# A change to a kernel

A Trainium2 kernel in raw Bass. Each change is traced through the code before it is run; then its result is given, and at the end why.

## The inputs

From the reference program:

~~~python
D_MODEL = 1024
BATCH = 1
SEQ = 128
DEPTH = 2
DEC_BATCH = 1
DEC_SEQ = 512
PAST_LEN = 128
GRID_W = 64
BLOCK = 128
A_HEADS = 8
A_KV_HEADS = 2
A_HEAD_DIM = 64
WINDOW = 128
B_HEADS = 4
B_DK = 128
B_DV = 128
CHUNK = 64
SHORT_CONV = 3
C_HEADS = 8
C_Q_LORA = 384
C_KV_LORA = 256
C_NOPE = 128
C_ROPE = 64
C_V = 128
D_FF = 2816
FFN_CONV = 3
ROPE_BASE = 10000.0
EPS = 1e-6
N_MOD = 6
A_Q = A_HEADS * A_HEAD_DIM
A_KV = A_KV_HEADS * A_HEAD_DIM
B_QK = B_HEADS * B_DK
B_VW = B_HEADS * B_DV
B_CONV_CH = 2 * B_QK + B_VW
EVEN_IN = A_Q + 2 * A_KV + B_CONV_CH + B_VW + 4 * B_HEADS
EVEN_OUT = A_Q + B_VW
ODD_IN = C_Q_LORA + C_KV_LORA + C_ROPE
kernel_name = "hybrid_diffusion_prefix_trunk_step"
~~~

The reference program's inputs, by name, type and shape:

~~~text
x_prompt: float32 [1, 128, 1024]
x_sample: float32 [1, 512, 1024]
cache_attn_k: float32 [1, 1, 128, 2, 64]
cache_attn_v: float32 [1, 1, 128, 2, 64]
state_delta_fwd: float32 [1, 1, 4, 128, 128]
state_delta_bwd: float32 [1, 1, 4, 128, 128]
cache_mla_ckv: float32 [1, 1, 128, 256]
cache_mla_kpe: float32 [1, 1, 128, 64]
c: float32 [1, 1024]
c_ctx: float32 [1024]
w_mod: float32 [2, 1024, 6144]
b_mod: float32 [2, 6144]
norm_pre: float32 [2, 2, 1024]
norm_post: float32 [2, 2, 1024]
ffn_w_up: float32 [2, 1024, 5632]
ffn_conv: float32 [2, 3, 5632]
ffn_w_down: float32 [2, 2816, 1024]
ev_w_in: float32 [1, 1024, 2832]
ev_conv: float32 [1, 3, 1536]
ev_a_log: float32 [1, 2, 4]
ev_dt_bias: float32 [1, 2, 4]
ev_sink: float32 [1, 8]
ev_out_norm: float32 [1, 128]
ev_w_out: float32 [1, 1024, 1024]
od_w_in: float32 [1, 1024, 704]
od_q_norm: float32 [1, 384]
od_kv_norm: float32 [1, 256]
od_w_q_up: float32 [1, 384, 1536]
od_w_kv_up: float32 [1, 256, 2048]
od_w_out: float32 [1, 1024, 1024]
~~~

## The kernel

This version passes the check below. Parts that the changes do not touch are left out, as marked.

~~~python
from contextlib import ExitStack
import numpy as np
import concourse.bass as bass
from concourse import mybir
ALU = mybir.AluOpType
ACT = mybir.ActivationFunctionType
AX_X = mybir.AxisListType.X
F32 = mybir.dt.float32
F32R = mybir.dt.float32r
P = 128
D = 1024
KD = D // P
PROMPT, SAMPLE, PAST = 128, 512, 128
P0, S0 = 1, 130
TW = 644
# ... lines 16 to 20 left out
A_HEADS, A_HD = 8, 64
A_Q, A_KV = 512, 128
B_HEADS = 4
C_HEADS, C_Q, C_KV, C_NOPE, C_ROPE, C_V = 8, 384, 256, 128, 64, 128
D_FF = 2816
FCH = D_FF // P
FH = FCH // 2
# ... lines 28 to 31 left out
V_C, V_PRE, V_POST, V_ECONV, V_QN, V_KVN, V_ON = 0, 16, 48, 80, 116, 119, 121
V_FCONV, V_BMOD = 128, 392
(C_ID, C_ONES, C_SWAP, C_TRIU, C_TRIL) = range(5)
C_AMASK, C_COS, C_SIN = 5, 9, 13
# ... lines 36 to 39 left out
N_CONST = C_LEVEL + LEVELS
# ... lines 41 to 81 left out
def build(nc, a, outs):
    BL = block_table()
    N0_EVEN_IN, N0_EVEN_OUT, N0_FFN0 = 0, 23, 31
# ... lines 85 to 93 left out
    def S(name):
        if name not in sems:
            sems[name] = stack.enter_context(nc.semaphore(name))
        return sems[name]
# ... lines 98 to 102 left out
        before = NORMS[:[name for name, _, _ in NORMS].index(tag)]
# ... lines 104 to 131 left out
    def place(name, shape, off, dt=F32):
        return nc.alloc_sbuf_tensor_at(name, [P] + shape, dt, offset=BASE + 4 * off)
# ... lines 134 to 136 left out
    R_F = region(KD * TW)
    R_RAW = region(2 * KMAX * P)
    R_W = region(4 * KMAX * P)
    R_CONST = region(17 * P)
# ... lines 141 to 146 left out
    R_T = region(6 * al(TW))
    R_A = region((NT + 3) * P + 16 + SAMPLE)
# ... lines 149 to 158 left out
    CT = place("consts", [N_CONST, P], R_CONST)
    VC = place("vec_cols", [512], R_VC)
    MOD = [place(f"mod{l}", [96], R_MOD + 96 * l) for l in range(2)]
# ... lines 162 to 176 left out
    MROW0 = place("mod_first_rows", [512], R_T + 1024)
    VR = [place(f"vec_rows{b}", [P], R_T + P * b) for b in range(4)]
# ... lines 179 to 185 left out
    KTOK = place("k_tok", [NT, 4, P], R_F)
    VTOK = place("v_tok", [NT, 4, P], R_F + NT * 4 * P)
    gate_at = [R_T + 5 * al(TW)]
    def gate(name, n):
        o = gate_at[0]
        gate_at[0] += al(n)
        assert gate_at[0] <= R_T + 6 * al(TW)
# ... lines 193 to 220 left out
    RB = [blocks(f"r_blocks{c}", R_T + 512 * c) for c in range(2)]
    DB = [blocks(f"a_blocks{c}", R_T + 512 * c + 256) for c in range(2)]
    KL = [hslot(f"k_state{c}", 9 * c + 8) for c in range(2)]
    ST = [hslot(f"state{c}", 18 + c) for c in range(2)]
    OD = place("o_delta", [4, TW], R_G + 14 * TW)
    MSLOTS = 4
    MW = [place(f"w_mod_raw{s}", [2 * D], R_RAW + s * 2 * D) for s in range(MSLOTS)]
    MROUNDS = 5
    MPARTS = KD * MROUNDS
# ... lines 230 to 236 stand in the diff
    CTXK = place("k_ctx_cols", [PAST], R_T + 1024)
    AV = place("v_attn_tok", [NT + 1, P], R_A)
    AKC = place("k_ctx_rows", [P], R_A + (NT + 1) * P)
    AKO = place("k_out_rows", [P], R_A + (NT + 2) * P)
    SNK = place("sink_b", [8], R_A + (NT + 3) * P)
    SNK8 = place("sink_scaled", [8], R_A + (NT + 3) * P + 8)
    ROTA = place("rotated_a", [SAMPLE], R_A + (NT + 3) * P + 16)
    ONSQ = [place(f"on_sq{s}", [TW], R_G + 6 * TW + s * al(TW)) for s in range(2)]
    ONRL = [place(f"on_rstd{s}", [TW], R_G + 6 * TW + (2 + s) * al(TW)) for s in range(2)]
# ... lines 246 to 265 left out
    CP = [place(f"c_probs{s}", [640], R_T + 640 * s) for s in range(2)]
    CPT = [place(f"c_probs_t{s}", [640], R_T + 1280 + 640 * s) for s in range(2)]
    CSM = place("c_small", [256], R_T + 2560)
    ROT = place("rotated", [512], R_T + 2816)
    PS = stack.enter_context(nc.psum_tensor("ps", [P, 8 * 512], F32))
    def bank(b, n=512, p=P):
        return PS[0:p, b * 512:b * 512 + n]
# ... lines 273 to 276 left out
    def const(c, n=1):
        return CT[:, c, :] if n == 1 else CT[:, c:c + n, :]
# ... lines 279 to 281 left out
    def before(n, by_vector):
        return sum((name in ("even_out", "down", "odd_out")) == by_vector for name, _ in BL[:n])
# ... lines 284 to 306 left out
    ATT = list(range(1, NT)) + [0]
    def att_local(t):
        return (128, 256) if t == 0 else (128 if t == 1 else 0, 384 if t == NT - 1 else 512)
    def att_tiles(t):
        if t == 0:
            return [(128, 0)]
        return ([(0, t - 1)] if t > 1 else []) + [(128, t), (256, NT)] + ([(384, t + 1)] if t < NT - 1 else [])
    def cols(m, s, odd):
        return m[:, :, :].rearrange("p h (b two s) -> p (h b) two s", two=2, s=s)[:, :, odd, :]
    BANK_A, BANK_B, BANK_C = (0, 3), (1, 4), (2, 5)
# ... lines 317 to 322 left out
    def compact1(k, off, b, h, s):
        c0 = k * 512 + off + 32 * h
        return PS[half(b), c0:c0 + 32].rearrange("p (b s) -> p b s", s=s)
    def level_const(k):
        return CT[:, C_LEVEL:, :].rearrange("p c n -> p (c n)")[:, B64 * k:B64 * k + B64].unsqueeze(1).broadcast_to([P, 4, B64])
    def b4(ap):
        return ap.rearrange("p (h c) -> p h c", c=B64)
    def per_head(m, g0):
        return m[:, g0:g0 + 4].unsqueeze(2).broadcast_to([P, 4, P])
    def mod_columns_of(i):
        return (i + 1) // 3, 2 * D * ((i + 1) % 3)
    ALLU = [(t, c + 4 * g2) for t in ATT for c in range(4) for g2 in range(2)]
    A_ROPE = (4, 0, 1, 2, 3)
    ON_AT = [4 + 8 * h for h in range(B_HEADS)]
    def on_head(u, step):
        return ON_AT.index(u - step) if u - step in ON_AT else None
    ODDU = [(h, t) for h in range(C_HEADS) for t in ATT]
    def c_turned(u):
        return sum(1 if t == 0 else 2 for _, t in ODDU[:u])
    def rope_bank(i):
        return 6 if i == 0 else 2 * (odd_blocks(2 * i)[2] % 2)
    def row(m, j):
        return m[:, j, :] if isinstance(j, int) else m[:, bass.ds(j, 1), :].rearrange("p o c -> p (o c)")
    def vcol(base, j):
        return VC[:, base + j:base + j + 1] if isinstance(j, int) else VC[:, bass.ds(j + base, 1)]
    def q4(ap):
        return ap.rearrange("p (h c) -> p h c", c=P)
    def gates(t):
# ... lines 351 to 364 stand in the diff
        act.wait_ge(S("c_pv"), u + 1)
        act.activation(Hh[:, h, TILES[t]:TILES[t] + P], COUT, ACT.Copy).then_inc(S("c_out_hi"), 1)
    with stack:
        block = stack.enter_context(nc.Block())
        @block.sync
        def _(sp):
            def raw_free(n):
                if not isinstance(n, int) or n >= 2:
                    sp.wait_ge(w_lo, n - 1)
            def load(n, src, slot=None, k=None):
# ... lines 375 to 377 left out
                sp.dma_start(RAW[slot][:, 0:k, 0:src.shape[-1]], src).then_inc(w_landed[slot], 16)
# ... lines 379 to 382 left out
            def rows(dst, r0, src):
                sp.dma_start(dst[r0:r0 + src.shape[0], :], src).then_inc(S("vec_landed"), 16)
            consts = a["consts"].rearrange("p (c n) -> p c n", n=P)
            sp.dma_start(CT[:, 0:C_LEVEL, :], consts[:, 0:C_LEVEL, :]).then_inc(S("consts_landed"), 16)
# ... lines 387 to 399 left out
            for t in range(NT):
                src = a["x_prompt"][0] if t == 0 else a["x_sample"][0, (t - 1) * P:t * P, :]
                sp.dma_start(XR[t][:, :], src).then_inc(S("x_landed"), 16)
# ... lines 403 to 405 left out
            for n in range(23):
                if n < E_AB:
                    load(n, ein_v[:, :, (6 + n) * P:(7 + n) * P])
                elif n == E_AB:
                    load(n, ein_v[:, :, 22 * P:22 * P + 16])
                    for dst, name in ((DTB, "ev_dt_bias"), (EAL, "ev_a_log")):
                        src = a[name][0].rearrange("(o d) h -> o (d h)", o=1).broadcast_to([P, 8])
                        sp.dma_start(dst[:, :], src).then_inc(S("side_landed"), 16)
# ... lines 414 to 418 left out
            sp.dma_start(CT[:, C_LEVEL:, :], consts[:, C_LEVEL:, :]).then_inc(S("consts_landed"), 16)
            sp.wait_ge(proj_done, N0_EVEN_IN + 23)
            for c, name in enumerate(("state_delta_fwd", "state_delta_bwd")):
                sp.dma_start(ST[c][:, :, :], a[name][0, 0].rearrange("h k v -> k h v")).then_inc(S("side_landed"), 16)
            sp.dma_start(AKC[:, :], a["cache_attn_k"][0, 0].rearrange("t g d -> t (g d)")).then_inc(S("attn_side_landed"), 16)
            sp.dma_start(AV[:, NT, :], a["cache_attn_v"][0, 0].rearrange("t g d -> t (g d)")).then_inc(S("attn_side_landed"), 16)
            sp.dma_start(SNK[:, :], a["ev_sink"].broadcast_to([P, 8])).then_inc(S("attn_side_landed"), 16)
            def mod_load(u):
                if u >= MSLOTS:
                    sp.wait_ge(S("mod_done"), KD + u - MSLOTS + 1)
# ... lines 429 to 437 left out
            sp.dma_start(new_v[0, 0].rearrange("t g d -> t (g d)"), AV[:, 0, :]).then_inc(S("out_written"), 16)
            sp.wait_ge(S("mod_done"), KD + MPARTS)
# ... lines 440 to 468 left out
            for h in range(C_HEADS):
                nr, nq, nk, nv = odd_blocks(h)
                c0 = h * (C_NOPE + C_ROPE)
                if h % 2 == 0:
                    c1 = c0 + C_NOPE
# ... lines 474 to 476 left out
                if h % 2 == 0:
                    raw_free(nv)
                    for x in range(2):
                        c1 = 2 * P * (h + x) + P
                        sp.dma_start(RAW[nv % 2][:, x:4:2, :], kvup_v[:, :, c1:c1 + P]).then_inc(w_landed[nv % 2], 16)
# ... lines 482 to 496 left out
        def _(pool):
# ... lines 498 to 505 left out
            pool.wait_ge(S("mod_done"), 4)
            zero_gaps(S("gpsimd_filled"), *H2)
            pool.wait_ge(S("x_turned"), 2 * NT)
            pool.wait_ge(S("mod_done"), KD)
# ... lines 510 to 517 left out
            for r in range(NT):
# ... lines 519 to 535 left out
                for c in range(2):
                    mask = CT[:, (C_TRIU, C_TRIL)[c]:(C_TRIU, C_TRIL)[c] + 1, :].broadcast_to([P, 4, P])
                    pool.tensor_tensor(DQ[c][:, :, :], DQ[c][:, :, :], mask, ALU.mult).then_inc(S("decay_masked"), 1)
# ... lines 539 to 569 left out
        def _(act):
            def hi(n, slot=None, k=None, landed=None):
                slot = n % 2 if slot is None else slot
                k = BL[n][1] if k is None else k
                act.wait_ge(w_landed[slot], landed_by(n) if landed is None else landed)
                if not isinstance(n, int) or n >= 2:
                    act.wait_ge(proj_done, n - 1)
                act.activation(WH[slot][:, 0:k, :], RAW[slot][:, 0:k, :], ACT.Copy).then_inc(w_hi, 1)
            def squares(tag, src, ready, count):
                for k in range(count):
# ... lines 580 to 582 left out
                    act.activation(SQ[k % 2][:, 0:TW], src(k), ACT.Square).then_inc(S("norm_sq"), 1)
# ... lines 584 to 586 left out
            def inverse_root(tag, features):
# ... lines 588 to 590 left out
                act.activation(RST[:, :], RST[:, :], ACT.Exp, scale=-0.5).then_inc(S("norm_rstd"), 1)
            def pre_norm(tag, l, i, ready, between=None):
# ... lines 593 to 601 left out
                for k in range(KD):
                    for q, c0, c1 in CONDS:
                        act.wait_ge(*of("scaled", tag, 2 * k + q + 1))
                        col = 2 * (3 * i * 8 + k) + q
                        act.activation(Hh[:, k, c0:c1], TN[k % 3][:, c0:c1], ACT.Identity,
                                       bias=MOD[l][:, col:col + 1]).then_inc(S("norm_hh"), 1)
# ... lines 608 to 621 left out
            act.activation(SCE[:, :], VC[:, 0:16], ACT.Exp, scale=-1.0).then_inc(S("exp_c"), 1)
            for t in range(NT):
                act.wait_ge(S("x_turned"), 2 * t + 1)
                act.activation(X[:, 0:4, TILES[t]:TILES[t] + P], bank(6).rearrange("p (k c) -> p k c", c=P),
                               ACT.Copy).then_inc(S("x_evac_a"), 1)
# ... lines 627 to 641 left out
            def l2_root(c):
# ... lines 643 to 645 left out
                act.activation(halves(RL[c % 2][:, :]), pair(4 + 2 * (c % 2)), ACT.Ln, bias=EPSC[:, 0:1]).then_inc(S("norm_ln"), 1)
                act.wait_ge(*of("ln", "l2", c + 1))
                act.activation(RL[c % 2][:, :], RL[c % 2][:, :], ACT.Exp, scale=-0.5).then_inc(S("norm_rstd"), 1)
                if c + 2 < 8:
                    l2_square(c + 2)
            def gate_exps():
# ... lines 652 to 654 left out
                act.activation(ZA[:, :], ZA[:, :], ACT.Exp, scale=-1.0).then_inc(S("gate_act"), 1)
                act.wait_ge(S("gate_act"), 2)
                act.activation(ZA[:, :], ZA[:, :], ACT.Ln, bias=1.0).then_inc(S("gate_act"), 1)
                act.activation(gates(BETA), abv(1), ACT.Exp, scale=-1.0).then_inc(S("gate_act"), 1)
                act.activation(EAL[:, :], EAL[:, :], ACT.Exp).then_inc(S("gate_act"), 1)
            def k_rows(t):
                act.wait_ge(S("kv_turned"), 2 * t + 1)
                act.activation(KTOK[:, t, :, :], q4(bank(4 + 2 * (t % 2))), ACT.Copy).then_inc(S("k_tok"), 1)
            for n in range(23):
# ... lines 664 to 667 left out
                if n < E_AB:
# ... lines 669 to 671 left out
                    act.activation(halves(U[n % 2][:, :]), pair(b), ACT.Copy).then_inc(S("e_u"), 1)
                    act.activation(halves(Y[n % 2][:, :]), pair(b), ACT.Copy,
                                   scale=VC[:, V_ECONV + 12 + n:V_ECONV + 13 + n]).then_inc(evac_a, 1)
                elif n == E_AB:
                    act.activation(halves(AB[0:16, :]), pair(b, p=16), ACT.Copy).then_inc(evac_a, 1)
                elif n < E_GATE:
                    act.activation(halves(QA[:, n - E_QA, :]), pair(b), ACT.Copy).then_inc(evac_a, 1)
# ... lines 679 to 692 left out
                if n == E_QA + 5:
                    act.wait_ge(S("decay_sums"), 1)
                    act.activation(EB[:, :], GC[:, :], ACT.Exp).then_inc(S("gate_exp"), 1)
                    act.activation(EK[:, :], GT[:, :], ACT.Exp).then_inc(S("gate_exp"), 1)
# ... lines 697 to 702 left out
            for r in range(NT):
                for c in range(2):
# ... lines 705 to 708 left out
                    act.activation(QG[c][:, :, :], q4(bank(BANK_B[c])), ACT.Exp).then_inc(S("eg"), 1)
                    act.wait_ge(*both("d_abs", c, r + 1))
                    act.activation(DQ[c][:, :, :], DQ[c][:, :, :], ACT.Exp, scale=-1.0).then_inc(S("d_exp"), 1)
# ... lines 712 to 718 left out
                def z_copy(lv):
                    for c in range(2):
                        act.wait_ge(*both("z_done", c, LEVELS * r + lv + 1))
                        rows = slice(0, P) if lv < LEVELS - 1 else half(c)
                        act.activation(ZS[c][rows, :, :], b4(PS[rows, BANK_A[c] * 512:BANK_A[c] * 512 + 256]), ACT.Copy
                                       ).then_inc(S("z_written"), 1)
                z_copy(1)
                for c in range(2):
                    t = tile_of(r, c)
                    g0 = 8 * t + 4 * c
                    for h in range(4):
                        last = act.activation(VB[c][:, h, :], VTOK[:, t, h, :], ACT.Copy, scale=BETA[:, g0 + h:g0 + h + 1])
                    last.then_inc(S("vb_ready"), 1)
                if r == 0:
                    act.wait_ge(S("va_turned"), 1)
                    act.activation(AV[:, 0:4, :], q4(bank(7)), ACT.Copy).then_inc(S("v_rows"), 1)
                for lv in range(2, LEVELS):
                    z_copy(lv)
                    if r == 0 and lv == 3:
                        act.wait_ge(S("va_turned"), 2)
                        act.activation(AV[:, 4, :], bank(7, P), ACT.Copy).then_inc(S("v_rows"), 1)
                for c in range(2):
# ... lines 741 to 743 left out
                    for b in range(2):
                        last = act.activation(RS[c][half(b), :, half(b)], RB[c][half(b), :, :], ACT.Copy)
                    last.then_inc(S("r_diagonal"), 1)
                if r < NT - 1:
                    for c in range(2):
                        act.wait_ge(*both("uw_done", c, r + 1))
                        act.activation(UU[c][:, :, :], q4(bank(BANK_A[c])), ACT.Copy).then_inc(S("u_written"), 1)
            def on_step(u):
                h = on_head(u, 0)
                if h is not None:
                    if h == 0:
                        for c in range(2):
                            act.wait_ge(*both("o_done", c, NT))
                        act.wait_ge(*filled("od_gaps"))
                    if h >= 2:
                        act.wait_ge(*of("stat", "on", 2 * (h - 1)))
                    act.activation(ONSQ[h % 2][:, :], OD[:, h, :], ACT.Square).then_inc(S("norm_sq"), 1)
                for hf in range(2):
                    cs = slice(hf * HW, hf * HW + HW)
                    h = on_head(u, 2 + 2 * hf)
                    if h is not None:
                        act.wait_ge(*of("stat", "on", 2 * h + hf + 1))
                        if h >= 2:
                            act.wait_ge(S("on_gated"), 2 * (h - 1))
                        act.activation(ONRL[h % 2][:, cs], bank(7, HW), ACT.Ln, scale=1.0 / P, bias=EPSC[:, 0:1]
                                       ).then_inc(S("norm_ln"), 1)
                    h = on_head(u, 3 + 2 * hf)
                    if h is not None:
                        act.wait_ge(*of("ln", "on", 2 * h + hf + 1))
                        act.activation(ONRL[h % 2][:, cs], ONRL[h % 2][:, cs], ACT.Exp, scale=-0.5).then_inc(S("norm_rstd"), 1)
                h = on_head(u, 8)
                if h is not None:
                    act.wait_ge(S("on_gated"), 2 * h + 2)
                    act.activation(Hh[:, 4 + h, :], OD[:, h, :], ACT.Copy).then_inc(S("on_hi"), 1)
            def att_out(i, sem):
# ... lines 779 to 804 stand in the diff
                for m in range(8):
                    act.wait_ge(proj_done, n0 + m + 1)
                    hi(n0 + m + 2)
                    f_chunk(tag, l, 0, m, m % 2, evacuated(n0 + m))
                rstd(tag, D)
            out_proj(N0_EVEN_OUT, "post00", 0)
            def ffn(l):
                for half in range(2):
                    n0 = N0_FFN[l] + half * (2 * FH + KD)
                    c0 = FH * (2 * l + half)
                    v0 = V_FCONV + (3 * l + 1) * 2 * FCH + half * FH
                    def body(j, ks):
                        c = c0 + j
                        for b in range(2):
# ... lines 819 to 821 left out
                            hi(n + 2, slot=slot, k=ks, landed=landed_by(n0 + b + 2) + 16 * j)
# ... lines 823 to 826 left out
                            act.activation(halves(U[b][:, :]), pair(2 * slot), ACT.Copy).then_inc(S("f_u"), 1)
                            act.activation(halves(Y[b][:, :]), pair(2 * slot), ACT.Copy, scale=vcol(v0 + b * FCH, j)
# ... lines 829 to 832 left out
                        act.activation(row(Gh, j)[:, 1:643], GP[:, 1:643], ACT.Copy).then_inc(S("g_hi_written"), 1)
# ... lines 834 to 841 left out
                    with act.Fori(0, KD // 2 - 1) as i:
                        for b in range(2):
                            act.wait_ge(proj_done, n1 + b + 1 + 2 * i)
                            hi(n1 + b + 2 + 2 * i, slot=(n1 + b) % 2, k=FH, landed=landed_by(n1 + b + 2) + 16 * i)
                            if half:
                                f_chunk(tag, l, 1, 2 * i + b, b, (evac_v, before(n1, True) + b + 1 + 2 * i))
                    for b in range(2):
                        n = n1 + KD - 2 + b
                        act.wait_ge(proj_done, n + 1)
                        if n + 2 < len(BL):
                            hi(n + 2)
# ... lines 853 to 860 left out
            act.activation(CKV[:, :, 0:PAST], bank(6, 256).rearrange("p (k c) -> p k c", c=P), ACT.Copy).then_inc(S("c_ctx"), 1)
            act.activation(KPT[:, 0:PAST], PS[:, 6 * 512 + 256:6 * 512 + 384], ACT.Copy).then_inc(S("c_ctx"), 1)
            for m in range(6):
# ... lines 864 to 867 left out
                act.activation(halves(dst), pair(2 * (n % 2)), ACT.Copy).then_inc(evac_a, 1)
                if m == 2:
                    squares("cq", lambda k: CQ[:, k, :], lambda k: act.wait_ge(*evacuated(N0_ODD_IN + k)), 3)
                    rstd("cq", C_Q)
                    for k in range(3):
                        act.wait_ge(S("cq_scaled"), k + 1)
                        act.activation(CQh[:, k, :], CQ[:, k, :], ACT.Copy).then_inc(S("cq_hi"), 1)
# ... lines 875 to 878 left out
            for k in range(2):
                act.wait_ge(S("ckv_scaled"), k + 1)
                act.activation(CKh[:, k, :], CKV[:, k, :], ACT.Copy).then_inc(S("ckv_hi"), 1)
            def head_evac(h):
# ... lines 883 to 892 left out
                for n, dst, src in todo:
# ... lines 894 to 898 left out
                    act.activation(dst, src, ACT.Copy).then_inc(evac_a, 1)
            def odd_turned_copy(u):
# ... lines 901 to 904 left out
                if t != 0:
                    act.wait_ge(S("c_turned"), c_turned(u) + 1)
                    act.activation(CPT[s][:, 512:640], PS[:, CTP + 512:CTP + 640], ACT.Copy).then_inc(S("c_pt7"), 1)
                act.wait_ge(S("c_turned"), c_turned(u + 1))
                w = P if t == 0 else 512
                act.activation(CPT[s][:, 0:w], PS[:, CTP:CTP + w], ACT.Copy).then_inc(S("c_pt"), 1)
            head_evac(0)
            for u, (h, t) in enumerate(ODDU):
# ... lines 913 to 919 left out
                act.activation(CP[s][:, 0:w], PS[:, CSC:CSC + w], ACT.Exp, bias=CSM[:, 64 + u:65 + u],
                               scale=(C_NOPE + C_ROPE) ** -0.5, accum_out=CSM[:, 128 + u:129 + u]).then_inc(S("c_exp"), 1)
# ... lines 922 to 931 left out
            for t in range(NT):
                act.wait_ge(S("y_turned"), 2 * t + 1)
                act.activation(XR[t][:, 0:512], bank(6), ACT.Copy).then_inc(S("y_rows_a"), 1)
        @block.vector
        def _(dve):
            steps = {}
            def step(ins, signal="dve_step"):
                steps[signal] = steps.get(signal, 0) + 1
                ins.then_inc(S(signal), 1)
                dve.wait_ge(S(signal), steps[signal])
            def w_rest(n, slot=None, k=None):
                slot = n % 2 if slot is None else slot
                k = BL[n][1] if k is None else k
                dve.wait_ge(w_hi, n + 1)
                dve.tensor_tensor(WL[slot][:, 0:k, :], RAW[slot][:, 0:k, :], WH[slot][:, 0:k, :].bitcast(F32),
                                  ALU.subtract).then_inc(w_lo, 1)
            def sums(tag, count):
                for k in range(count):
# ... lines 950 to 952 left out
                    else:
                        dve.wait_ge(*of("sum", tag, k))
                        dve.tensor_tensor(ACC[:, :], ACC[:, :], SQ[k % 2][:, :], ALU.add).then_inc(S("norm_sum"), 1)
            def pre_norm(tag, l, i):
# ... lines 957 to 964 left out
                for k in range(KD):
                    if k >= 3:
                        dve.wait_ge(*h_ready(tag, k - 3))
                    for q, c0, c1 in CONDS:
                        dve.scalar_tensor_tensor(TN[k % 3][:, c0:c1], X[:, k, c0:c1], PA[l][i][:, 2 * k + q:2 * k + q + 1],
                                                 RST[:, c0:c1], ALU.mult, ALU.mult).then_inc(S("norm_scaled"), 1)
# ... lines 971 to 973 left out
            def post_norm(tag):
                dve.wait_ge(*of("rstd", tag, 1))
                for k in range(KD + 1):
                    if k < KD:
# ... lines 978 to 980 left out
                        dve.tensor_tensor(TN[k % 2][:, :], F[:, k, :], RST[:, :], ALU.mult).then_inc(S("norm_delta"), 1)
                    if k >= 1:
                        dve.wait_ge(*of("delta", tag, k))
                        dve.tensor_tensor(X[:, k - 1, :], X[:, k - 1, :], TN[(k - 1) % 2][:, :], ALU.add).then_inc(S("norm_x"), 1)
# ... lines 985 to 990 left out
            def gains(l, i, part, signal="dve_step"):
                dst, vec, op = ((PA, V_PRE, ALU.add), (PG, V_POST, ALU.mult))[part - 1]
                m0 = 2 * 8 * (3 * i + part)
                v0 = vec + (2 * l + i) * 8
                step(dve.scalar_tensor_tensor(
                    dst[l][i][:, :].rearrange("p (k q) -> p k q", q=2),
                    MOD[l][:, m0:m0 + 16].rearrange("p (k q) -> p k q", q=2), 1.0,
                    VC[:, v0:v0 + 8].unsqueeze(2).broadcast_to([P, 8, 2]), op, ALU.mult), signal)
# ... lines 999 to 1002 left out
            dve.tensor_copy(VC[:, 0:122], bank(4, 122)).then_inc(S("vec_cols"), 1)
# ... lines 1004 to 1010 left out
            for t in range(NT):
                dve.wait_ge(S("x_turned"), 2 * t + 2)
                dve.tensor_copy(X[:, 4:8, TILES[t]:TILES[t] + P], q4(bank(7))).then_inc(S("x_evac_v"), 1)
            dve.wait_ge(*filled("eps"))
            dve.wait_ge(S("mod_done"), KD)
            dve.tensor_copy(MROW0[:, :], bank(0)).then_inc(S("mod_rows"), 1)
# ... lines 1017 to 1022 left out
            for c in range(12):
# ... lines 1024 to 1027 left out
                dve.scalar_tensor_tensor(y[:, 1:643], u[:, 0:642], VC[:, V_ECONV + c:V_ECONV + c + 1], y[:, 1:643],
                                         ALU.mult, ALU.add).then_inc(S("e_conv"), 1)
                dve.wait_ge(S("e_conv"), 2 * c + 1)
                dve.scalar_tensor_tensor(y[:, 1:643], u[:, 2:644], VC[:, V_ECONV + 24 + c:V_ECONV + 25 + c], y[:, 1:643],
                                         ALU.mult, ALU.add).then_inc(S("e_conv"), 1)
# ... lines 1033 to 1049 left out
            for c in range(8):
# ... lines 1051 to 1053 left out
                dve.scalar_tensor_tensor(QKV[:, c, 1:643], QKV[:, c, 1:643], P ** -0.5 if c < 4 else 1.0,
                                         [ACC, RST][c % 2][:, 1:643], ALU.mult, ALU.mult).then_inc(S("l2_done"), 1)
# ... lines 1056 to 1064 left out
            for t in range(NT):
# ... lines 1066 to 1068 left out
                dve.tensor_copy(VTOK[:, t, :, :], q4(bank(5 + 2 * (t % 2)))).then_inc(S("v_tok"), 1)
            ident4 = level_const(L_ID)
            def mod_rows(i):
                dve.wait_ge(S("mod_done"), KD * (i + 2))
                dve.tensor_copy(MROW[:, :], bank(6)).then_inc(S("mod_rows"), 1)
# ... lines 1074 to 1077 left out
            def rope_a(r, part):
# ... lines 1079 to 1086 left out
                else:
                    dve.wait_ge(S("a_rotated"), r + 1)
                    dve.wait_ge(S("a_cosine"), r + 1)
                    dve.tensor_tensor(dst, dst, ROTA[:, :], ALU.add).then_inc(S("a_roped"), 1)
# ... lines 1091 to 1094 left out
            for r in range(NT):
                n0, t0 = LEVELS * r, (LEVELS - 1) * r
                for c in range(2):
# ... lines 1098 to 1101 left out
                    dve.tensor_tensor(DQ[c][:, :, :], q4(bank(BANK_B[c])), per_head(GC, g0), ALU.subtract).then_inc(S("d_args"), 1)
# ... lines 1103 to 1114 left out
                for c in range(2):
                    dve.wait_ge(*both("level_ready", c, n0 + 1))
                    dve.tensor_tensor(TB[c][:, :, :], BS[c][0][:, :, :], ident4, ALU.add).then_inc(S("t_written"), 1)
                    dve.wait_ge(*both("z_done", c, n0 + 1))
                    dve.tensor_tensor(RB[c][:, :, :], b4(bank(BANK_A[c], 256)), ident4, ALU.add).then_inc(S("r_written"), 1)
                for lv in range(1, LEVELS - 1):
# ... lines 1121 to 1147 left out
                    if r == 1 and lv == 3:
                        dve.wait_ge(S("attn_side_landed"), 48)
                        dve.tensor_scalar(SNK8[:, :], SNK[:, :], A_HD ** 0.5, None, ALU.mult).then_inc(S("k_attn"), 1)
# ... lines 1151 to 1159 left out
                for c in range(2):
                    dve.wait_ge(*both("uw_done", c, r + 1))
                    if r < NT - 1:
                        dve.tensor_copy(WT[c][:, :, :], q4(bank(BANK_C[c]))).then_inc(S("w_written"), 1)
                for c in range(2):
                    if r < NT - 1:
                        dve.wait_ge(*both("ws_done", c, r + 1))
                        dve.wait_ge(*both("u_written", c, r + 1))
                        dve.tensor_tensor(VB[c][:, :, :], UU[c][:, :, :], q4(bank(BANK_B[c])), ALU.subtract).then_inc(S("v_new"), 1)
                    else:
                        dve.tensor_copy(VB[c][:, :, :], q4(bank(BANK_A[c]))).then_inc(S("v_new"), 1)
                for c in range(2):
# ... lines 1172 to 1174 left out
                    if r < NT - 1:
                        for h in range(4):
                            q0 = BANK_A[c] * 512 + P * h
                            last = dve.scalar_tensor_tensor(ST[c][:, h, :], ST[c][:, h, :], ELC[c][:, h:h + 1],
                                                            PS[:, q0:q0 + P], ALU.mult, ALU.add)
                        last.then_inc(S("state_done"), 1)
                    else:
                        dve.tensor_copy(ST[c][:, :, :], q4(bank(BANK_A[c]))).then_inc(S("state_done"), 1)
                    dst = OD[:, :, T0:T0 + P]
                    first = r < 2 or (r == NT - 1 and c == 0)
                    if first:
                        dve.tensor_copy(dst, q4(bank(BANK_C[c]))).then_inc(S("o_done"), 1)
                    else:
# ... lines 1188 to 1191 left out
                        dve.tensor_tensor(dst, dst, q4(bank(BANK_C[c])), ALU.add).then_inc(S("o_done"), 1)
            def on_step(u):
                h = on_head(u, 6)
                if h is not None:
                    dve.wait_ge(*of("rstd", "on", 2 * h + 2))
                    dve.scalar_tensor_tensor(OD[:, h, :], OD[:, h, :], VC[:, V_ON:V_ON + 1], ONRL[h % 2][:, :],
                                             ALU.mult, ALU.mult).then_inc(S("on_gated"), 1)
                h = on_head(u, 7)
                if h is not None:
                    dve.wait_ge(S("on_gated"), 2 * h + 1)
                    dve.tensor_tensor(OD[:, h, :], OD[:, h, :], SG[:, h, :], ALU.mult).then_inc(S("on_gated"), 1)
                h = on_head(u, 9)
                if h is not None:
                    if h == 2:
                        dve.wait_ge(S("state_out"), 32)
                    dve.wait_ge(S("on_hi"), h + 1)
                    dve.tensor_tensor(Hl[:, 4 + h, :], OD[:, h, :], Hh[:, 4 + h, :].bitcast(F32), ALU.subtract
                                      ).then_inc(S("on_lo"), 1)
            def rope(dst, b, turned, n):
                dve.wait_ge(turned, n)
# ... lines 1212 to 1261 stand in the diff
                dve.wait_ge(sem, value + m - b)
                sem, value = of("sum", tag, b)
                dve.wait_ge(sem, value + m - b)
                dve.tensor_tensor(ACC[:, :], ACC[:, :], SQ[b][:, :], ALU.add).then_inc(S("norm_sum"), 1)
            def out_evac(n0, tag):
                step(dve.memset(ACC[:, :], 0.0))
                for m in range(8):
                    dve.wait_ge(proj_done, n0 + m + 1)
                    dve.tensor_copy(halves(F[:, m, :]), pair(2 * ((n0 + m) % 2))).then_inc(evac_v, 1)
                    w_rest(n0 + m + 2)
                    add_square(tag, m, m % 2)
            def ffn(l):
                for half in range(2):
                    n0 = N0_FFN[l] + half * (2 * FH + KD)
                    c0 = FH * (2 * l + half)
                    v0 = V_FCONV + 3 * l * 2 * FCH + half * FH
                    def body(j, ks):
                        c = c0 + j
                        for b in range(2):
                            w_rest(n0 + 2 + b + 2 * j, slot=(n0 + b) % 2, k=ks)
                            dve.wait_ge(evac_a, before(n0, False) + b + 1 + 2 * j)
                            y, u = Y[b], U[b]
                            dve.scalar_tensor_tensor(y[:, 1:643], u[:, 0:642], vcol(v0 + b * FCH, j), y[:, 1:643],
                                                     ALU.mult, ALU.add).then_inc(S(f"f_conv{b}"), 1)
                            dve.wait_ge(S(f"f_conv{b}"), 2 * c + 1)
                            last = dve.scalar_tensor_tensor(y[:, 1:643], u[:, 2:644], vcol(v0 + b * FCH + 4 * FCH, j), y[:, 1:643],
                                                            ALU.mult, ALU.add)
# ... lines 1289 to 1293 left out
                        dve.tensor_tensor(GP[:, 1:643], SILU_A[:, 1:643], Y[1][:, 1:643], ALU.mult).then_inc(S("f_gated"), 1)
# ... lines 1295 to 1302 left out
                    if half == 1:
                        dve.wait_ge(evac_v, before(n1, True))
                        dve.wait_ge(S("g_lo_written"), FH * (2 * l + half + 1))
                        step(dve.memset(ACC[:, :], 0.0))
                    def down(i, last):
                        for b in range(2):
# ... lines 1309 to 1314 left out
                            else:
                                dve.tensor_tensor(halves(row(F, m)), pair(2 * slot), halves(row(F, m)), ALU.add
# ... lines 1317 to 1346 left out
            for k in range(2):
                dve.scalar_tensor_tensor(CKV[:, k, PAST:KW], CKV[:, k, PAST:KW], VC[:, V_KVN + k:V_KVN + k + 1], RST[:, :],
                                         ALU.mult, ALU.mult).then_inc(S("ckv_scaled"), 1)
# ... lines 1350 to 1353 left out
            dve.tensor_copy(CROW[:, :, :], bank(6, 256).rearrange("p (k c) -> p k c", c=P)).then_inc(S("c_out_rows"), 1)
# ... lines 1355 to 1372 left out
            for u, (h, t) in enumerate(ODDU):
# ... lines 1374 to 1382 left out
                dve.tensor_scalar(CP[s][:, 0:w], CP[s][:, 0:w], CSM[:, 192 + u:193 + u], None, ALU.mult).then_inc(S("c_normed"), 1)
# ... lines 1384 to 1397 left out
            for t in range(NT):
                dve.wait_ge(S("y_turned"), 2 * t + 2)
                dve.tensor_copy(XR[t][:, 512:1024], bank(7)).then_inc(S("y_rows_v"), 1)
        @block.tensor
        def _(pe):
# ... lines 1403 to 1422 left out
            def stat(sem, src, b=4):
# ... lines 1424 to 1465 left out
            def turn(out, src, rows=P):
                return pe.transpose(out, src, IDENT[0:rows, 0:rows])
# ... lines 1468 to 1545 left out
            def mod_piece(r, k):
# ... lines 1547 to 1556 left out
                if r == 0 and k == 3:
# ... lines 1558 to 1561 left out
                    turn(hb(7, 2), QA[:, 4, P0:P0 + P]).then_inc(S("va_turned"), 1)
# ... lines 1563 to 1683 left out
            pe.wait_ge(S("a_roped"), 5)
            def on_stat(u):
                for hf in range(2):
                    h = on_head(u, 1 + 2 * hf)
                    if h is not None:
                        pe.wait_ge(*of("sq", "on", h + 1))
                        if h == 0 and hf == 0:
                            pe.wait_ge(S("mod_cols"), MROUNDS + 1)
                        else:
# ... lines 1693 to 1747 stand in the diff
            pe.wait_ge(S("on_lo"), B_HEADS)
            pe.wait_ge(*filled("o_attn_gaps"))
            for m in range(8):
                proj(N0_EVEN_OUT + m, H)
            def ffn(l, tag):
                pe.wait_ge(*filled(f"h_gaps{l}"))
                pe.wait_ge(*filled(f"g_edges{l}"))
                for half in range(2):
                    n0 = N0_FFN[l] + half * (2 * FH + KD)
# ... lines 1757 to 1774 left out
            for k in range(2):
                turn(hb(6, k), CROW[:, k, :])
            turn(hb(6, 2), KROW[:, :]).then_inc(S("c_ctx_turned"), 1)
# ... lines 1778 to 1784 left out
            pe.matmul(bank(7), const(C_SWAP), KPT[:, PAST + S0:PAST + S0 + SAMPLE], start=True, stop=True).then_inc(S("k_swapped"), 1)
            pe.wait_ge(S("c_ctx"), 2)
            pe.wait_ge(S("ckv_scaled"), 2)
            for k in range(2):
                turn(hb(6, k), CKV[:, k, PAST + P0:PAST + P0 + P])
            turn(hb(6, 2), KPT[:, PAST + P0:PAST + P0 + P]).then_inc(S("c_out_turned"), 1)
            def head_proj(h):
# ... lines 1792 to 1810 left out
                for kt_tile in range(NT + 1):
                    k0 = 0 if kt_tile == NT else PAST + TILES[kt_tile]
                    q0 = 1024 * slot + 2 * P * kt_tile if kt_tile < 4 else 1024 * (1 - slot) + 2 * P * (kt_tile - 4)
# ... lines 1814 to 1816 left out
            def rope_swap(i):
                nr, _, _, nv = odd_blocks(2 * i)
# ... lines 1819 to 1821 left out
                pe.matmul(bank(rope_bank(i)), const(C_SWAP), QPE[i % 2][:, S0:S0 + SAMPLE], start=True, stop=True).then_inc(S("q_swapped"), 1)
# ... lines 1823 to 1849 left out
            def c_values(u, ahead):
# ... lines 1851 to 1856 left out
                tiles = [(0, 0)] if t == 0 else [(x, 1 + x) for x in range(4)] + [(4, NT)]
# ... lines 1858 to 1896 left out
def kernel(**inputs):
# ... lines 1898 to 1902 left out
    ins = {name: nc.dram_tensor(f"in_{name}", v.shape, mybir.dt.from_np(v.dtype), kind="ExternalInput").ap()
# ... lines 1904 to 1908 left out
~~~

## The check

Each version is built for the chip and then run in the instruction-level simulator with its race detector on. The run must end, and the outputs must be finite and agree with the reference within bounds. A version can fail by a data race, a semaphore race, a deadlock, NaN or inf, wrong values, a read of memory that it has not written, or a refusal by the build. The simulator fills memory that was never written with NaN and refuses most reads of bytes that still belong to an earlier tile.

## Change 1, to the kernel above

~~~diff
--- before.py
+++ after.py
@@ -230,7 +230,7 @@
     MROW = place("mod_rows", [512], R_T + 4 * al(TW))
     SM = [place(f"scores{s}", [512], R_F + 1024 + 512 * s) for s in range(2)]
     PR = [place(f"probs{s}", [512], R_F + 2048 + 512 * s) for s in range(2)]
-    PT = [place(f"probs_t{s}", [512], R_F + 3072 + 512 * s) for s in range(2)]
+    PT2 = [place(f"probs_t{s}", [2, 512], o) for s, o in enumerate((R_F + 3072, R_T + 1152))]
     ASM = place("attn_small", [256], R_F + 4096)
     OA = [place(f"o_attn{s}", [512], R_F + 512 * s) for s in range(2)]
     KW = PAST + TW
@@ -351,14 +351,15 @@
         return t[:, :].rearrange("p (t d h) -> p t d h", d=2, h=4)
     def abv(kind):
         return ABC[:, :].rearrange("p (t d k h) -> p t d k h", d=2, k=2, h=4)[:, :, :, kind, :]
-    def att_copy_a(act, u):
-        t, h = ALLU[u]
-        c0, c1 = att_local(t)
-        act.wait_ge(S("a_turned"), u + 1)
-        if u >= 2:
-            act.wait_ge(S("a_pv"), u - 1)
-        act.activation(PT[u % 2][:, c0:c1], PS[:, 1024 + 512 * (u % 2) + c0:1024 + 512 * (u % 2) + c1], ACT.Copy
-                       ).then_inc(S("a_pt"), 1)
+    ALLP = ALLU[0::2]
+    NP = len(ALLP)
+    def att_copy_a(act, p):
+        c0, c1 = att_local(ALLP[p][0])
+        act.wait_ge(S("a_turned"), p + 1)
+        if p >= 2:
+            act.wait_ge(S("a_pv"), p - 1)
+        src = PS[:, 1024:2048].rearrange("p (g c) -> p g c", g=2)
+        act.activation(PT2[p % 2][:, :, c0:c1], src[:, :, c0:c1], ACT.Copy).then_inc(S("a_pt"), 1)
     CSC, CTP, COUT = 4 * 512, 6 * 512, PS[:, 7 * 512 + 256:7 * 512 + 384]
     def odd_out_hi(act, u):
         h, t = ODDU[u]
@@ -779,26 +780,28 @@
                 t = ATT[i]
                 act.wait_ge(S("oa_turned"), i + 1)
                 act.activation(Hh[:, 0:4, TILES[t]:TILES[t] + P], q4(bank(6)), ACT.Copy).then_inc(S(sem), 1)
-            for u, (t, h) in enumerate(ALLU):
-                s = u % 2
+            for p, (t, c) in enumerate(ALLP):
                 c0, c1 = att_local(t)
-                act.wait_ge(S("a_max"), u + 1)
-                if u >= 2:
-                    act.wait_ge(S("a_turned"), u - 1)
-                act.activation(PR[s][:, c0:c1], SM[s][:, c0:c1], ACT.Exp, bias=ASM[:, 64 + u:65 + u],
-                               scale=A_HD ** -0.5, accum_out=ASM[:, 128 + u:129 + u]).then_inc(S("a_exp"), 1)
-                act.activation(ASM[:, 192 + u:193 + u], SNK[:, h:h + 1], ACT.Exp, bias=ASM[:, 64 + u:65 + u]
-                               ).then_inc(S("a_sink"), 1)
-                if u >= 1:
-                    att_copy_a(act, u - 1)
-                if u in (2, 3):
-                    if u == 2:
-                        act.wait_ge(S("mod_done"), KD + MPARTS)
-                    hi(N0_EVEN_OUT + u - 2)
-                on_step(u)
-                if u % 8 == 3 and t != ATT[0]:
+                act.wait_ge(S("a_max"), p + 1)
+                if p:
+                    act.wait_ge(S("a_turned"), p)
+                for s in range(2):
+                    u = 2 * p + s
+                    act.activation(PR[s][:, c0:c1], SM[s][:, c0:c1], ACT.Exp, bias=ASM[:, 64 + u:65 + u],
+                                   scale=A_HD ** -0.5, accum_out=ASM[:, 128 + u:129 + u]).then_inc(S("a_exp"), 1)
+                act.wait_ge(S("a_sink_below"), p + 1)
+                act.activation(ASM[:, 192 + 2 * p:194 + 2 * p], ASM[:, 192 + 2 * p:194 + 2 * p], ACT.Exp).then_inc(S("a_sink"), 1)
+                if p:
+                    att_copy_a(act, p - 1)
+                if p == 1:
+                    act.wait_ge(S("mod_done"), KD + MPARTS)
+                    hi(N0_EVEN_OUT)
+                    hi(N0_EVEN_OUT + 1)
+                on_step(2 * p)
+                on_step(2 * p + 1)
+                if p % 4 == 1 and t != ATT[0]:
                     att_out(ATT.index(t) - 1, "oa_hi")
-            att_copy_a(act, len(ALLU) - 1)
+            att_copy_a(act, NP - 1)
             att_out(NT - 1, "oa_hi")
             def out_proj(n0, tag, l):
                 act.preload_act_table_set("natural_log_exp_and_others")
@@ -1212,50 +1215,57 @@
                 step(dve.tensor_tensor(ROT[:, :], bank(b), CT[:, C_SIN:C_SIN + 4, :].rearrange("p a b -> p (a b)"), ALU.mult))
                 step(dve.tensor_tensor(dst, dst, CT[:, C_COS:C_COS + 4, :].rearrange("p a b -> p (a b)"), ALU.mult))
                 return dve.tensor_tensor(dst, dst, ROT[:, :], ALU.add)
-            def att_scale(u):
-                t, h = ALLU[u]
+            def att_scale(p):
+                t, c = ALLP[p]
                 i = ATT.index(t)
-                dve.wait_ge(S("a_sink"), u + 1)
-                step(dve.tensor_tensor(ASM[:, u:u + 1], ASM[:, 128 + u:129 + u], ASM[:, 192 + u:193 + u], ALU.add))
-                step(dve.reciprocal(ASM[:, u:u + 1], ASM[:, u:u + 1]))
-                dve.wait_ge(S("a_pv"), u + 1)
-                if u % 8 == 0 and i >= 2:
+                u = 2 * p
+                dve.wait_ge(S("a_sink"), p + 1)
+                step(dve.tensor_tensor(ASM[:, u:u + 2], ASM[:, 128 + u:130 + u], ASM[:, 192 + u:194 + u], ALU.add))
+                step(dve.reciprocal(ASM[:, u:u + 2], ASM[:, u:u + 2]))
+                dve.wait_ge(S("a_pv"), p + 1)
+                if p % 4 == 0 and i >= 2:
                     dve.wait_ge(S("oa_turned"), i - 1)
-                q0 = (4 + u % 2) * 512 + 64 * h
-                dve.tensor_scalar(OA[i % 2][:, 64 * h:64 * h + 64], PS[:, q0:q0 + 64], ASM[:, u:u + 1], None, ALU.mult
-                                  ).then_inc(S("oa_scaled"), 1)
+                out = OA[i % 2][:, :].rearrange("p (g c d) -> p c g d", g=2, d=A_HD)[:, c]
+                dve.tensor_tensor(out, bank(4 + p % 2, P).rearrange("p (g d) -> p g d", g=2),
+                                  ASM[:, u:u + 2].unsqueeze(2).broadcast_to([P, 2, A_HD]), ALU.mult).then_inc(S("oa_scaled"), 1)
             def att_lo(i):
                 t = ATT[i]
                 dve.wait_ge(S("oa_hi"), i + 1)
                 dve.tensor_tensor(Hl[:, 0:4, TILES[t]:TILES[t] + P], q4(bank(6)),
                                   Hh[:, 0:4, TILES[t]:TILES[t] + P].bitcast(F32), ALU.subtract).then_inc(S("oa_lo"), 1)
-            for u, (t, h) in enumerate(ALLU):
-                s = u % 2
+            for p, (t, c) in enumerate(ALLP):
                 c0, c1 = att_local(t)
-                dve.wait_ge(S("a_scores"), u + 1)
-                if u >= 2:
-                    dve.wait_ge(S("a_exp"), u - 1)
-                dve.tensor_tensor_reduce(SM[s][:, c0:c1], PS[:, 512 * s + c0:512 * s + c1],
-                                         CT[:, C_AMASK:C_AMASK + 4, :].rearrange("p a b -> p (a b)")[:, c0:c1],
-                                         1.0, SNK8[:, h:h + 1], ALU.add, ALU.max, ASM[:, u:u + 1]).then_inc(S("a_rowmax"), 1)
-                dve.wait_ge(S("a_rowmax"), u + 1)
-                dve.tensor_scalar(ASM[:, 64 + u:65 + u], ASM[:, u:u + 1], -A_HD ** -0.5, None, ALU.mult).then_inc(S("a_max"), 1)
-                if u >= 2:
-                    att_scale(u - 2)
-                if u % 8 == 4 and t != ATT[0]:
+                dve.wait_ge(S("a_scores"), p + 1)
+                for s in range(2):
+                    u, h = 2 * p + s, c + 4 * s
+                    if p:
+                        dve.wait_ge(S("a_exp"), u - 1)
+                    dve.tensor_tensor_reduce(SM[s][:, c0:c1], PS[:, 512 * s + c0:512 * s + c1],
+                                             CT[:, C_AMASK:C_AMASK + 4, :].rearrange("p a b -> p (a b)")[:, c0:c1],
+                                             1.0, SNK8[:, h:h + 1], ALU.add, ALU.max, ASM[:, u:u + 1]).then_inc(S("a_rowmax"), 1)
+                u = 2 * p
+                dve.wait_ge(S("a_rowmax"), u + 2)
+                dve.tensor_scalar(ASM[:, 64 + u:66 + u], ASM[:, u:u + 2], -A_HD ** -0.5, None, ALU.mult).then_inc(S("a_max"), 1)
+                dve.wait_ge(S("a_max"), p + 1)
+                dve.tensor_tensor(ASM[:, 192 + u:194 + u], ASM[:, 64 + u:66 + u],
+                                  SNK[:, :].rearrange("p (g c) -> p c g", g=2)[:, c], ALU.add).then_inc(S("a_sink_below"), 1)
+                if p >= 2:
+                    att_scale(p - 2)
+                if p % 4 == 2 and t != ATT[0]:
                     att_lo(ATT.index(t) - 1)
-                if u == 0:
+                if p == 0:
                     mod_rows(MROUNDS - 1)
-                if u == 3:
+                if p == 1:
                     mod_out(MROUNDS - 1)
-                if u in (3, 4):
-                    w_rest(N0_EVEN_OUT + u - 3)
-                if 5 <= u < 12:
-                    i = u - 4
-                    gains(i // 4, i // 2 % 2, 1 + i % 2)
+                    w_rest(N0_EVEN_OUT)
+                    w_rest(N0_EVEN_OUT + 1)
+                if p == 2:
+                    for i in range(1, 8):
+                        gains(i // 4, i // 2 % 2, 1 + i % 2)
                 on_step(u)
-            att_scale(len(ALLU) - 2)
-            att_scale(len(ALLU) - 1)
+                on_step(u + 1)
+            att_scale(NP - 2)
+            att_scale(NP - 1)
             att_lo(NT - 1)
             def add_square(tag, m, b):
                 sem, value = of("sq", tag, b + 1)
@@ -1693,55 +1703,57 @@
                             pe.wait_ge(*of("ln", "on", 2 * h + hf))
                         pe.matmul(bank(7, HW), ONES, ONSQ[h % 2][:, hf * HW:hf * HW + HW], start=True, stop=True
                                   ).then_inc(S("norm_stat"), 1)
-            def att_scores(u):
-                t, h = ALLU[u]
-                if u >= 2:
-                    pe.wait_ge(S("a_rowmax"), u)
+            def att_scores(p):
+                t, h = ALLP[p]
+                if p:
+                    pe.wait_ge(S("a_rowmax"), 2 * p)
                 for c, kt_tile in att_tiles(t):
                     for g2 in range(2):
                         kt = CTXK[half(g2), :] if kt_tile == NT else QA[half(g2), 4, TILES[kt_tile]:TILES[kt_tile] + P]
                         last = pe.matmul(PS[:, 512 * g2 + c:512 * g2 + c + P], QA[half(g2), h, TILES[t]:TILES[t] + P], kt,
                                          start=True, stop=True)
-                last.then_inc(S("a_scores"), 2)
-            def att_turn(u):
-                t, h = ALLU[u]
-                pe.wait_ge(S("a_exp"), u + 1)
-                if u >= 2:
-                    pe.wait_ge(S("a_pt"), u - 1)
-                for c, _ in att_tiles(t):
-                    last = turn(PS[:, 1024 + 512 * (u % 2) + c:1024 + 512 * (u % 2) + c + P], PR[u % 2][:, c:c + P])
+                last.then_inc(S("a_scores"), 1)
+            def att_turn(p):
+                t, _ = ALLP[p]
+                if p:
+                    pe.wait_ge(S("a_pt"), p)
+                for s in range(2):
+                    pe.wait_ge(S("a_exp"), 2 * p + s + 1)
+                    for c, _ in att_tiles(t):
+                        last = turn(PS[:, 1024 + 512 * s + c:1024 + 512 * s + c + P], PR[s][:, c:c + P])
                 last.then_inc(S("a_turned"), 1)
-            def att_values(u):
-                t, h = ALLU[u]
-                i = ATT.index(t)
-                pe.wait_ge(S("a_pt"), u + 1)
-                if u >= 2:
-                    pe.wait_ge(S("oa_scaled"), u - 1)
-                out = PS[:, (4 + u % 2) * 512 + 64 * h:(4 + u % 2) * 512 + 64 * h + 64]
+            def att_values(p):
+                t, _ = ALLP[p]
+                pe.wait_ge(S("a_pt"), p + 1)
+                if p >= 2:
+                    pe.wait_ge(S("oa_scaled"), p - 1)
                 tiles = att_tiles(t)
-                for x, (c, kt_tile) in enumerate(tiles):
-                    last = pe.matmul(out, PT[u % 2][:, c:c + P], AV[:, kt_tile, 64 * (h // 4):64 * (h // 4) + 64],
-                                     start=(x == 0), stop=(x == len(tiles) - 1))
+                for s in range(2):
+                    out = PS[:, (4 + p % 2) * 512 + 64 * s:(4 + p % 2) * 512 + 64 * s + 64]
+                    for x, (c, kt_tile) in enumerate(tiles):
+                        last = pe.matmul(out, PT2[p % 2][:, s, c:c + P], AV[:, kt_tile, 64 * s:64 * s + 64],
+                                         start=(x == 0), stop=(x == len(tiles) - 1))
                 last.then_inc(S("a_pv"), 1)
             def att_out(i):
-                pe.wait_ge(S("oa_scaled"), 8 * (i + 1))
+                pe.wait_ge(S("oa_scaled"), 4 * (i + 1))
                 if i:
                     pe.wait_ge(S("oa_lo"), i)
                 for k in range(4):
                     last = turn(hb(6, k), OA[i % 2][:, P * k:P * k + P])
                 last.then_inc(S("oa_turned"), 1)
-            for u in range(len(ALLU) + 2):
-                if u < len(ALLU) and u % 2 == 0:
-                    att_scores(u)
-                if 1 <= u <= len(ALLU):
-                    att_turn(u - 1)
-                if u >= 2:
-                    att_values(u - 2)
-                if u == 1:
+            for p in range(NP + 2):
+                if p < NP:
+                    att_scores(p)
+                if 1 <= p <= NP:
+                    att_turn(p - 1)
+                if p >= 2:
+                    att_values(p - 2)
+                if p == 0:
                     mod_turn(MROUNDS + 1, MROW, 7)
-                on_stat(u)
-                if u % 8 == 3 and u > 8:
-                    att_out(u // 8 - 1)
+                on_stat(2 * p)
+                on_stat(2 * p + 1)
+                if p % 4 == 1 and 4 < p < NP:
+                    att_out(p // 4 - 1)
             att_out(NT - 1)
             pe.wait_ge(S("oa_hi"), NT)
             pe.wait_ge(S("oa_lo"), NT)
~~~

### Trace

1. The hunks in order.
 - Placement: `PT` (two of 512) becomes `PT2` (two of [2, 512]), at R_F+3072 and R_T+1152.
 - Helpers: `ALLP = ALLU[0::2]`, `NP`. `att_copy_a` copies banks 2 and 3 in one ACT instruction; waits on `a_turned` and `a_pv`, increments `a_pt`.
 - ACT loop: 20 pairs; two exps, one in-place sink exp on ASM[192+2p..], new wait `a_sink_below`, both `hi` calls at p=1, two `on_step` calls.
 - DVE: pair-wise `att_scale`, max scaling and sink argument; `mod_out` and `w_rest` at p=1, `gains` at p=2.
 - PE: `att_scores`, `att_turn`, `att_values` and `att_out` by pair; `mod_turn` at p=0; output banks 4+p%2, columns 0..127.

2. Placement. PT2[0] covers R_F+3072..4096, exactly the two old PT buffers; ASM starts at 4096. PR ends at 3072. PT2[1] covers R_T+1152..2176. CTXK covers R_T+1024..1152 and is live in attention: it touches without overlap. MROW starts at R_T+4*al(TW), at least 2576. The gates start at R_T+5*al(TW). RB and DB end at R_T+1024. ROTA is in R_A, ONSQ/ONRL/OD in R_G. Some placements (lines 162 to 220) are left out; no printed one that is live in attention overlaps. For dead delta-phase data, the first write of PT2[1] is ACT's at p=2, behind `a_max` 3, hence behind all of DVE's delta rounds. After attention, `memset(ACC)` on DVE follows `att_lo(NT - 1)`, which follows the last `a_pv`. Closed as far as the printed lines go.

3. Indexing. ALLU pairs are (t,c),(t,c+4), so ALLP[p]=(t,c), with u=2p for head c and u+1 for head c+4. `SNK.rearrange("p (g c) -> p c g")[:, c]` gives SNK[c], SNK[c+4]: correct. The OA view "p (g c d) -> p c g d" at c starts at 64*(4g+c)=64h, as before. Values use `AV[..., 64 * s:...]`, where s equals h//4. ASM indices reach 39, 103, 167 and 231 of 256. The sink value is exp(SNK - max/8), the same formula with the add moved to DVE.

4. Scores banks. PE p waits `a_rowmax` 2p, so both reads of banks 0 and 1 for pair p-1 are over. `a_scores` rises by 1 and DVE waits p+1. SM[s]: pair p-1 is exp number 2(p-1)+s+1 = u-1, exactly the wait. At p=0 no wait; at p=10, s=1 it waits 20; at p=19, s=1 it waits 38. Correct.

5. PR and banks 2/3. ACT p waits `a_turned` p before rewriting PR, which covers turn(p-1) of both halves. `att_turn(p)` waits `a_pt` p, the copy of pair p-1 from both banks, then `a_exp` 2p+1 and 2p+2. The copy of pair q waits `a_turned` q+1, and for q>=2 `a_pv` q-1, meaning values(q-2), the prior user of PT2[q%2]. For q=19: `a_pv` 18 covers pair 17. Does one activation spanning two banks hold up? The source is [P,2,w] from one start address; the Trainium skill's advanced page says TRN2 allows one instruction to read several PSUM banks. No PE write to either bank can be in flight. Closed.

6. Banks 4/5. values(p) writes after `oa_scaled` p-1, which is scale(p-2), same parity. DVE reads only after `a_pv` p+1. Does the second group with `start=True` in the same bank damage the first? The Trainium skill's PSUM page says `first_mm` clears bits, not data; group 0 is finished before group 1 starts and uses other columns, and matmuls complete in order, so one increment on the last covers both. Values stay whole.

7. ASM hazards. `a_rowmax` u+2 needs both reduces before the scaling reads ASM[u:u+2]. `a_max` p+1 precedes the sink add's read of ASM[64+u..]. ACT waits `a_sink_below` p+1 before the in-place exp; DVE waits `a_sink` before reading. The accumulator columns 128+u: DVE at iteration p has already waited `a_exp` 2p, covering pair p-2. In the tail, `a_sink` 20 comes from an activation behind both exps on ACT's strict FIFO queue; FIFO issue alone is not completion, but the PE's turn and `a_pv` do not precede this read either. The old tail has the same form with a sink exp directly behind exp 39. In the new tail the sink exp additionally sits behind the `a_sink_below` wait. The remaining question is whether in-order completion holds on ACT: the datapath is one pipeline fed in strict order, so the later result completes later. SNK is read by DVE after its own `attn_side_landed` 48 in round r=1.

8. DVE operands. The scale takes one PSUM tensor [P,2,64] and one SBUF tensor broadcast to [P,2,64], output SBUF: only one PSUM input, legal. It replaces a pointer scalar per head with the same product. Reciprocal is followed by a `step` wait.

9. Deadlock, first trips. PE p=0: scores(0), then `mod_turn`, whose row data comes from DVE's `mod_rows` at p=0, needing only `a_scores` 1 and earlier `mod_done`. No cycle. PE p=1: scores(1) on `a_rowmax` 2, turn(0) on exps 1 and 2. DVE p=1: `mod_out` follows `mod_turn`; `w_rest(23)` and `w_rest(24)` need ACT's `hi` calls at p=1, which need turn(0), already issued, and weights. Loads 23 and 24 need `w_lo` 22 and 23, already there; load 25 needs `w_lo` 24, given by DVE p=1, and `hi(25)` is later. Closed.

10. Deadlock, later. PE p=5: scores(5), turn(4), values(3), then `att_out(0)` waits `oa_scaled` 4, from DVE p=5 scale(3), which needs `a_pv` 4: already issued. ACT p=5 waits `oa_turned` 1; DVE p=6 `att_lo(0)` waits `oa_hi` 1. DVE p=10 runs scale(8), waits `oa_turned` 1, given at PE p=5. PE `att_out` runs at 5, 9, 13, 17 and once in the tail: five. ACT and DVE match with four plus tail. PE p=20: turn(19), values(18); p=21: values(19), needing `oa_scaled` 18 from DVE p=19.

11. Interleaved norm, head 0 (step 4). ACT p=2 squares, PE p=2 stat(5), ACT p=3 Ln then Exp, PE p=3 stat(7) behind that Ln, ACT p=4 second half, DVE p=5 both gates, ACT p=6 `on_hi`, DVE p=6 low part. ACT p=3 needs turn(2), issued earlier in PE p=3, and DVE p=3's `a_max`, issued before its scale. Head 3 (28): ACT and DVE p=18. Every wait points to work issued earlier. Bank 7: stat for head 0 waits `mod_cols` MROUNDS+1, from DVE p=1. The earlier `mod_turn` into bank 7 still follows DVE's `mod_rows`; its own waits are left out.

12. `gains` 1..7 at p=2 run after `mod_out` at p=1; DVE has waited on its own `a_rowmax` 6 and `a_max` 3 in between, so MOD's last columns are complete. `dve_step` is counted in order by the helper.

13. No fault was found. The riskiest new access is PT2[1] in R_T+1152..2176, closed in space by CTXK's end at 1152 and MROW's start at 2576 or above, and in time by `act.wait_ge(S("a_pv"), p - 1)`. What remains is the unprinted placements and any unprinted waiter on the renumbered semaphores. The forecast is a pass.

Verdict before the run: it passes the check (chance of passing: 86 in 100).

### Result

The version passed the check. It also gave the right result on a Trainium2 chip.

## Why change 1 passed

A near version failed with a data race:

~~~text
PsumBankConflict: PSUM bank conflict (core 0): Activation READ(ps) and the earlier PE WRITE(ps) both use PSUM bank 6, partitions 0-31, and nothing orders them: the earlier instruction is PE instruction #3544 and engine Activation is only synchronized with PE instructions through #3540.
Prior Instruction I-10781 :  PE Matmult out=[dt.float32@ps_set+3456:[[4096, 128], [1, 128]]] in=[dt.float32@consts_61_set:[[3200, 128], [1, 128]], dt.float32@o_attn0_172_set+384:[[512, 128], [1, 128]]] start_tensor_calc=True stop_tensor_calc=True is_transpose=True tile_size=(128, 128) tile_position=(0, 0)  update:S[oa_turned]++1
[cut]
~~~

From that version to this one:

~~~diff
--- before.py
+++ after.py
@@ -1753,5 +1753,5 @@
                 on_stat(2 * p)
                 on_stat(2 * p + 1)
-                if p % 4 == 1 and p > 4:
+                if p % 4 == 1 and 4 < p < NP:
                     att_out(p // 4 - 1)
             att_out(NT - 1)
~~~

The weak place is the number of times PE writes bank 6 for the last tile. The loop is `for p in range(NP + 2)` with NP = 20, so p reaches 21, and 21 % 4 == 1. The guard `4 < p < NP` keeps `att_out(p // 4 - 1)` to p = 5, 9, 13 and 17, positions 0 to 3 of `ATT`; `att_out(NT - 1)` after the loop does position 4 once.

With the near version's `p > 4`, p = 21 also calls `att_out(4)`, and the tail repeats it. The repeat waits only for `oa_scaled` 20 and `oa_lo` 4, both already met. ACT's wait for `oa_turned` 5 is satisfied by the first call, so nothing orders its copy of bank 6 with the second call's four transposes. The message fits: the write at ps_set+3456 is 6*512+384, the fourth block of bank 6, read from `o_attn0` (i = 4, 4 % 2 = 0); #3544 lies four after #3540, one call's worth of turns.

The old loop was protected by its numbers: 42 trips, `u % 8 == 3 and u > 8` hits 11, 19, 27 and 35, and 43 is outside. The deciding rule, no unordered accesses by two engines to one PSUM bank and quadrant, comes from the message and from the Trainium skill's PSUM page.

The trace in hindsight. The forecast was right. Step 10 decided it: "PE `att_out` runs at 5, 9, 13, 17 and once in the tail: five", which recounts correctly against ACT's and DVE's four plus one. It did not test p = 21 against the guard or state the bank 6 consequence, and step 13 named PT2[1] as riskiest instead.

One step is false in a clause. Step 7 says of the tail read in `att_scale(19)` that "the PE's turn and `a_pv` do not precede this read either". They do: `att_scale(18)` has already waited for `a_pv` 19, which `att_values(18)` gives at PE p = 20 after `att_turn(19)`, and `att_turn(19)` waited for `a_exp` 40. So both accumulator columns are ordered by semaphores. The conclusion stands. The other steps hold.

Steps 2 and 11 rested partly on left-out placements and waits. Step 7's in-order completion on ACT was inferred from queue order and was not needed; step 12's "so MOD's last columns are complete" was inferred from waits on later DVE instructions, not from a wait on those writes. The pass settles these doubts for the checker; on the chip the run shows a right result, not that each ordering is guaranteed.

To carry over. When a software-pipelined loop is regrouped and keeps its drain trips, evaluate every modulo-guarded call on the drain trips too, and count calls per PSUM bank against the waits of its readers.
